# A change to a kernel

A Trainium2 kernel in raw Bass. Each change is traced through the code before it is run; then its result is given, and at the end why.

## The inputs

From the reference program:

~~~python
D_MODEL = 4096
BATCH = 1
SEQ = 256
DEPTH = 1
MLA_HEADS = 16
Q_LORA_RANK = 1024
KV_LORA_RANK = 512
QK_NOPE_DIM = 128
QK_ROPE_DIM = 64
QK_HEAD_DIM = QK_NOPE_DIM + QK_ROPE_DIM
V_HEAD_DIM = 128
MLA_WIDTH = MLA_HEADS * V_HEAD_DIM
ROPE_THETA = 10000.0
Q_BLOCK = 128
DIL_GROUPS = ((128, 1), (512, 4), (2048, 16))
N_DIL_GROUPS = 3
DSWA_HEADS_PER_GROUP = 8
DSWA_HEADS = N_DIL_GROUPS * DSWA_HEADS_PER_GROUP
DSWA_HEAD_DIM = 128
DSWA_QKV_WIDTH = DSWA_HEADS * DSWA_HEAD_DIM
DSWA_WIDTH = DSWA_HEADS_PER_GROUP * DSWA_HEAD_DIM
REL_BUCKETS = 32
REL_MAX_DISTANCE = 1024
DEEPNORM_ALPHA = (2.0 * DEPTH) ** 0.25
DEEPNORM_BETA = (8.0 * DEPTH) ** -0.25
LN_EPS = 1e-5
RMS_EPS = 1e-6
NEG_INF = -1e30
IN_SPLITS = (
    Q_LORA_RANK,
    KV_LORA_RANK + QK_ROPE_DIM,
    DSWA_QKV_WIDTH,
    DSWA_QKV_WIDTH,
    DSWA_QKV_WIDTH,
    MLA_WIDTH,
    DSWA_WIDTH,
    D_MODEL,
    D_MODEL,
)
IN_WIDTH = sum(IN_SPLITS)
DSWA_V_START = IN_OFFSETS[3]
~~~

## The kernel

This version passes the check below. Parts that the changes do not touch are left out, as marked.

~~~python
import numpy as np
from contextlib import ExitStack, contextmanager
import concourse.bass as bass
from concourse import mybir
F32 = mybir.dt.float32
F32R = mybir.dt.float32r
ALU = mybir.AluOpType
ACT = mybir.ActivationFunctionType
AX = mybir.AxisListType
P = 128
D = 4096
SEQ = 256
TT = SEQ // P
Q_RANK, KV_RANK = 1024, 512
# ... lines 15 to 18 left out
NG, GH = len(GROUPS), 8
# ... lines 20 to 27 left out
COL_DQ = COL_KVA + KV_RANK + ROPE
COL_DK = COL_DQ + QKV_W
COL_DV = COL_DK + QKV_W
COL_GM = COL_DV + QKV_W
COL_GD = COL_GM + MLA_W
# ... lines 33 to 37 left out
PITCH = 768
CW = 512
# ... lines 40 to 44 left out
KT = D // P
QUAD = CW // HD
UNIT_Q = 2 * QHD
KV_PAIRS, OTHER_PAIRS, GATE_PAIRS = 6, 4, 7
PAIRS = KV_PAIRS + OTHER_PAIRS + GATE_PAIRS
QUADS = KT // 2
BLOCK_COLS = [COL_DK + CW * n for n in range(2 * KV_PAIRS)] + [COL_DQ + 4 * CW, COL_DQ + 5 * CW, COL_GD, COL_GD + CW] \
    + [COL_GM + CW, COL_GM + 2 * CW, COL_GM + 3 * CW, COL_RD + 7 * CW] \
    + [COL_RM + CW * n for n in range(8)] + [COL_RD + CW * n for n in range(1, 7)]
# ... lines 54 to 62 stand in the diff
    return (0, 2)[g] if g < 2 else (g - NQ + 1) % HIS
def hi_user_before(g):
    users = [n for n in range(max(0, g - 2 * HIS), g) if hi_buffer(n) == hi_buffer(g)]
    return users[-1] if users else None
def sevens_before(g):
    return sum(is_seven(n) for n in range(g))
def splits_before(g):
    return g + sevens_before(g)
def pair_loads(p):
    return [(0, 2, BLOCK_COLS[2 * p])] if BLOCK_COLS[2 * p + 1] == BLOCK_COLS[2 * p] + CW else \
# ... lines 73 to 78 stand in the diff
    return (1, 2) if p == KV_PAIRS + OTHER_PAIRS - 1 else (1, 2, 4)
def gated_before(p):
    return sum(len(gated_pieces(n)) for n in range(p))
def positions():
    t, p = np.meshgrid(np.arange(TT), np.arange(P), indexing="ij")
    return TT * p + t
# ... lines 85 to 149 left out
SEC = {s.name: s for s in SECTIONS}
# ... lines 151 to 159 left out
def slots_of(section):
    n = 0
    for ci, c in enumerate(section.chunks):
# ... lines 163 to 165 left out
class Steps:
    def __init__(self, engine, sem):
        self.engine, self.sem, self.n, self.i, self.per = engine, sem, 0, None, 0
    def enter(self, i, per):
        self.i, self.per, self.base = i, per, self.n
    def leave(self, turns_):
        if self.i is not None:
            assert self.n - self.base == self.per, (self.sem, self.n - self.base)
            self.n = self.base + self.per * turns_
            self.i = None
    def done(self, ins):
        ins.then_inc(self.sem, 1)
        self.n += 1
    def wait(self):
# ... lines 180 to 186 stand in the diff
ROWS = ROWS_LO + 3
def z_piece_of(k):
    return [n for n, end in enumerate(Z_CUTS[1:]) if k < end][0]
def bias_dmas(head):
    return TT if head < QUAD else 1
def bias_arrivals(head):
    return 16 * sum(bias_dmas(n) for n in range(head + 1) if n % 2 == head % 2)
def program(nc, x, emb_g, emb_b, rel_bias, w_in, qa_g, w_qb, kva_g, w_kvb, w_om, w_od, w_out, ln_g, ln_b, out):
    ident_c = nc.inline_tensor(np.eye(P, dtype=np.float32), name="identity_const").ap()
    rope_c = nc.inline_tensor(rope_table(), name="rope_const").ap()
    bucket_c = nc.inline_tensor(bucket_table(), name="bucket_const").ap()
# ... lines 198 to 203 stand in the diff
        base = (nc.sbuf_base + 31) // 32 * 32
# ... lines 205 to 213 stand in the diff
        oper_lo = sb("oper_lo", OPER + 32 * K, [P, KT, SEQ], F32R)
        w_raw = sb("w_raw", RINGS, [P, RING, 2 * CW])
        w_hi = sb("w_hi", RINGS + 16 * K, [P, RING, 2 * CW], F32R)
        w_lo = sb("w_lo", RINGS + 32 * K, [P, RING, 2 * CW], F32R)
        x_sb = sb("x_sb", R_A, [P, TT, D])
        am_hi = sb("am_hi", R_A, [P, MLA_HEADS, SEQ], F32R)
        am_lo = sb("am_lo", R_A + 16 * K, [P, MLA_HEADS, SEQ], F32R)
        resid = sb("resid", R_A, [P, TT, D])
        bucket_sb = sb("bucket_sb", R_B, [BUCKETS + NG, ROWLEN])
# ... lines 223 to 237 stand in the diff
        b_hi = sb("b_hi", R_B, [P, GH, SEQ], F32R)
        b_lo = sb("b_lo", R_B + 8 * K, [P, GH, SEQ], F32R)
        ln_g_row = sb("ln_g_row", R_B, [P, D])
        h_val = sb("h_val", R_C, [P, 4, SEQ])
        gm_sb = sb("gm_sb", R_C, [P, TT, MLA_W])
        gm_sig = sb("gm_sig", R_A, [P, 3, TT, CW])
        kva_hi = sb("kva_hi", R_C + 16 * K, [P, KV_RANK // P, SEQ], F32R)
        kva_lo = sb("kva_lo", R_C + 20 * K, [P, KV_RANK // P, SEQ], F32R)
        qa_sb = sb("qa_sb", R_C + 24 * K, [P, TT, Q_RANK])
        q_nope = sb("q_nope", R_C + 24 * K, [P, TT, 2, NOPE])
        q_rope = sb("q_rope", R_C + 26 * K, [P, TT, 2, ROPE])
        v_sb = sb("v_sb", R_C + 27 * K, [P, TT, 2, HD])
        qn_hi = sb("qn_hi", R_C + 29 * K, [P, 2, SEQ], F32R)
        a_sb = sb("a_sb", R_C, [P, TT, CW])
        dv_sb = sb("dv_sb", R_C + 4 * K, [P, TT, CW])
        dqT = sb("dqT", R_C + 8 * K, [P, QUAD, SEQ])
        dkT = sb("dkT", R_C + 12 * K, [P, QUAD, SEQ])
        o_sb = sb("o_sb", R_C + 16 * K, [P, NG, TT, QUAD, HD])
# ... lines 256 to 304 left out
        def sem(name):
            return ctx.enter_context(nc.semaphore(name))
        w_loaded = [sem(f"w_loaded{n}") for n in range(RING)]
        w_hi_ready, w_lo_ready, slot_done, acc_free = (sem(n) for n in ("w_hi_ready", "w_lo_ready", "slot_done", "acc_free"))
        x_loaded = [sem(f"x_loaded{n}") for n in range(XPARTS)]
        consts_loaded, bias_in = sem("consts_loaded"), sem("bias_in")
        vector_step, pool_step, sqrt_ready, var_ready = (sem(n) for n in ("vector_step", "pool_step", "sqrt_ready", "var_ready"))
        gains_ps, gains_ready = sem("gains_ps"), sem("gains_ready")
        z_ready, hT_ps, hT_hi, hT_val, hT_lo = (sem(n) for n in ("z_ready", "hT_ps", "hT_hi", "hT_val", "hT_lo"))
        rows_ps, rows_ready, rows_ready2, rows_stored = (sem(n) for n in ("rows_ps", "rows_ready", "rows_ready2", "rows_stored"))
        sumsq_ready, normed, nT_ps, nT_hi, nT_val, nT_lo = (sem(n) for n in ("sumsq_ready", "normed", "nT_ps", "nT_hi", "nT_val", "nT_lo"))
        kpe_roped, kpe_ps, kpe_hi_ready, kpe_lo_ready = (sem(n) for n in ("kpe_roped", "kpe_ps", "kpe_hi_ready", "kpe_lo_ready"))
        gate_sig, gm_loaded, gm_gated = sem("gate_sig"), sem("gm_loaded"), sem("gm_gated")
        (q_evac, q_roped, qnT_ps, qpT_ps, knT_ps, qn_hi_ready, qp_hi_ready, kn_hi_ready, qk_lo_ready, scores, negmax, probs_ready,
         probsT_ps, probsT0, probsT1, o_ps, gated_ready, gT_ps, am_hi_ready, am_lo_ready) = (
            sem(n) for n in ("q_evac", "q_roped", "qnT_ps", "qpT_ps", "knT_ps", "qn_hi_ready", "qp_hi_ready", "kn_hi_ready",
                             "qk_lo_ready", "scores", "negmax", "probs_ready", "probsT_ps", "probsT0", "probsT1", "o_ps",
                             "gated_ready", "gT_ps", "am_hi_ready", "am_lo_ready"))
        (dT_ps, dTA_ready, dTB_ready, dscores, dnegmax, dprobs_ready, dprobsT_ps, dprobsT_ready, do_ps, do_ready,
         mdiff_ready, mexp_ready, mix_ready, bT_ps, b_hi_ready, b_lo_ready) = (
            sem(n) for n in ("dT_ps", "dTA_ready", "dTB_ready", "dscores", "dnegmax", "dprobs_ready", "dprobsT_ps",
                             "dprobsT_ready", "do_ps", "do_ready", "mdiff_ready", "mexp_ready", "mix_ready", "bT_ps",
                             "b_hi_ready", "b_lo_ready"))
        dk_loaded, dv_loaded, dq_loaded, gd_loaded, ym_stored = (
            sem(n) for n in ("dk_loaded", "dv_loaded", "dq_loaded", "gd_loaded", "ym_stored"))
        sig_m_loaded, ym_loaded = ([sem(f"{name}{n}") for n in range(2)] for name in ("sig_m_loaded", "ym_loaded"))
        bias_loaded = [sem(f"bias_loaded{n}") for n in range(2)]
        (r_sig, merged, mT_ps, m_hi, m_lo, h_done, ln_zeroed, ln_raw_loaded, ln_hi, ln_lo,
         last_ps, last_taken, shift_ready, shift_ps, shift_rows_ready, offsets_ps, y_done, stored) = (
            sem(n) for n in ("r_sig", "merged", "mT_ps", "m_hi", "m_lo", "h_done",
# ... lines 335 to 340 stand in the diff
                             "quad_done", "p1_out", "u_done", "c_done", "c_gated", "blocks_stored", "fourth_stored", "raw_free",
                             "sig_d_loaded"))
        emb_loaded, x_again, ln_g_loaded = ([sem(f"{name}{n}") for n in range(2)] for name in ("emb_loaded", "x_again", "ln_g_loaded"))
        x_rows = x[0].rearrange("(p t) d -> p t d", t=TT)
        out_rows = out[0].rearrange("(p t) d -> p t d", t=TT)
        weights = {"in": w_in[0], "qb": w_qb[0], "kvb": w_kvb[0], "om": w_om[0], "od": w_od[0], "out": w_out[0]}
        left = {"h": (oper_hi, oper_lo), "qa": (qa_hi, qa_lo), "kva": (kva_hi, kva_lo), "am": (am_hi, am_lo),
                "b": (b_hi, b_lo)}
        block = ctx.enter_context(nc.Block())
        def tok(t):
            return slice(t * P, (t + 1) * P)
        def offsets(t, n):
            return (acc[0][:, 0, :], acc[0][:, 1, :], bA[:, :], bB[:, :], bC[:, :], acc[1][:, 0, :], acc[1][:, 1, :])[(t * LAST_BLOCKS + n) % 7]
        def store(engine, t, first, n):
            cols = slice(first * CW, (first + n) * CW)
            engine.wait_ge(y_done, t * LAST_BLOCKS + first + n)
# ... lines 357 to 386 left out
        def _(sp):
            for n in range(XPARTS):
                cols = slice(n * D // XPARTS, (n + 1) * D // XPARTS)
                sp.dma_start(x_sb[:, :, cols], x_rows[:, :, cols]).then_inc(x_loaded[n], 16)
            sp.wait_ge(x_loaded[XPARTS - 4], 16)
            def quad_loads():
                for g in range(NQ):
                    p, q = g // QUADS, g % QUADS
                    if g == 0:
# ... lines 396 to 401 stand in the diff
                        sp.wait_ge(raw_free, g - RAWS - (g - RAWS) // QUADS)
                    for i, n, col in pair_loads(p):
                        rows = w_in[0][2 * q * P:(2 * q + 2) * P, col:col + n * CW]
                        sp.dma_start(q_raw[g % RAWS].rearrange("p (a i) n -> p a (i n)", a=2)[:, :, i * CW:(i + n) * CW],
                                     rows.rearrange("(a p) n -> p a n", p=P)).then_inc(q_loaded[g % RAWS], 16)
                sp.wait_ge(quad_done, NQ - 2)
            for s in SECTIONS:
                if s.name == "gates":
                    quad_loads()
                with turns(nc, sp, s) as i:
                    first = [c.col if i is None else sp.snap(i * c.per + c.col) for c in s.chunks]
                    bare = [m for c, _, j, m in slots_of(s) if i is not None and j == 0 and c.col == 0]
                    for c, ci, j, n in slots_of(s):
                        if n not in bare:
                            wait_before_rewrite(sp, w_lo_ready, s, i, n + 1 if n + 1 in bare else n)
                        if s.name == "gates" and n == 3:
                            sp.wait_ge(quad_done, NQ - 1)
# ... lines 419 to 421 left out
                        sp.dma_start(ring, cols.rearrange("(a p) n -> p a n", p=P)).then_inc(w_loaded[n % RING], 16)
            for piece in LAST_STORES[0::2]:
                store(sp, *piece)
            sp.wait_ge(stored, 16 * len(LAST_STORES))
        @block.tensor
        def _(pe):
            def product(s, i, c, ci, j, n):
                if j == 0 and (i is not None or s.chunk0 + ci >= 2):
                    pe.wait_ge(acc_free, at(i, s.per_chunk, s.chunk0 + ci - 1))
                pe.wait_ge(w_lo_ready, at(i, s.per_slot, s.slot0 + n + 1))
                hi, lo = left[c.left]
                result = acc[(s.chunk0 + ci) % 2]
                for a in range(c.kt):
                    k = j * c.kt + a
                    first, last = k == 0, k == c.slots * c.kt - 1
# ... lines 437 to 444 left out
            def three(y, hi, lo, wh, wl, start, stop):
                pe.matmul(y, hi, wh, start=start, stop=False)
                pe.matmul(y, hi, wl, start=False, stop=False)
                return pe.matmul(y, lo, wh, start=False, stop=stop)
            def direct_quad(p, q):
                g = p * QUADS + q
                raw_lo, hi = q_low[g % RAWS], q_hi[hi_buffer(g)]
                banks = direct_banks(p)
                pe.wait_ge(q_lo_ready, splits_before(g + 1))
                if q:
# ... lines 455 to 457 left out
                    ins.then_inc(raw_free, 1)
# ... lines 459 to 462 left out
                    ins.then_inc(quad_done, 1)
                    return
                for i in range(2):
                    for t in range(TT):
                        if q == 0 and p:
                            if i == 0 and t == 0:
                                pe.wait_ge(p1_out, p)
                            else:
                                pe.wait_ge(u_done, 4 * (p - 1) + (1 if i == 0 else 2 if t == 0 else 4))
                        for a in range(2):
                            k = 2 * q + a
                            ins = three(banks[2 * i + t], oper_hi[:, k, tok(t)], oper_lo[:, k, tok(t)], hi[:, 2 * a + i, :],
                                        raw_lo[:, 2 * a + i, :], a == 0, False)
                ins.then_inc(quad_done, 1)
            def seven_quad(p, q):
                g, n = p * QUADS + q, SEVEN.index(q)
                raw_lo, hi = q_low[g % RAWS], q_hi[hi_buffer(g)]
                sum_lo = q_sum_low[sevens_before(g) % 2]
                first, last = n == 0, n == len(SEVEN) - 1
                p2, p3, p4, x = direct_banks(p)
                p1, p6, p7, p5 = mixed_banks(p)
                if p == 0 and first:
                    pe.wait_ge(acc_free, 4)
                    pe.wait_ge(t_lo_ready, len(SEVEN))
                elif first:
# ... lines 488 to 505 stand in the diff
                for p in range(PAIRS):
                    for q in range(QUADS):
                        if q in SEVEN:
                            seven_quad(p, q)
                        else:
                            direct_quad(p, q)
                pe.wait_ge(p1_out, PAIRS)
                pe.wait_ge(u_done, 4 * PAIRS)
            def last_slots(s, j0):
                for t in range(TT):
                    for j in range(j0, KT // 2):
                        if t == 0:
                            pe.wait_ge(w_lo_ready, s.slot0 + j + 1)
                        for a in range(2):
# ... lines 520 to 522 left out
                            pe.matmul(y, oper_hi[:, k, tok(t)], wh, start=False, stop=False)
# ... lines 524 to 573 left out
            def mla_side(step, unit1, head1, chunks):
                if step == 1:
                    pe.wait_ge(q_roped, unit1)
                    pe.wait_ge(acc_free, chunks)
# ... lines 578 to 621 left out
            def heads_T(g, i, free):
                pe.wait_ge(acc_free, free)
# ... lines 624 to 666 left out
            def side(s, i, c, ci, j):
# ... lines 668 to 681 left out
                elif c.side == "qa1":
                    if j == 6:
                        pe.wait_ge(normed, 2)
                        pe.wait_ge(c_done, 4 * PAIRS)
# ... lines 686 to 717 left out
            for s in SECTIONS:
                if s.name == "gates":
                    column_pairs()
                with turns(nc, pe, s) as i:
                    for c, ci, j, n in slots_of(s):
# ... lines 723 to 727 left out
                        if s.name == "unit0" and j == 0:
                            pe.wait_ge(nT_lo, (Q_RANK + KV_RANK) // P)
# ... lines 730 to 741 left out
            def shift_to_rows(t):
                pe.wait_ge(shift_ready, t + 1)
                pe.transpose(bD[0:ROWS, tok(t)], shift_cols[:, t, 0:ROWS], ident).then_inc(shift_ps, 1)
# ... lines 745 to 763 left out
        def _(act):
# ... lines 765 to 791 left out
            def t_high(n):
                act.wait_ge(t_made, n + 1)
                act.activation(t_hi[:, n, :, :], t_val[:, :, :], ACT.Copy).then_inc(t_hi_ready, 1)
            def quad_high(g):
                r, h = g % RAWS, hi_buffer(g)
                if hi_user_before(g) is not None:
                    act.wait_ge(quad_done, hi_user_before(g) + 1)
                elif g:
# ... lines 800 to 810 stand in the diff
                if p:
                    act.wait_ge(fourth_stored, 16 * p)
                    act.wait_ge(blocks_stored, 32 * p)
                act.activation(c_sb[0], mixed_banks(p)[0], ACT.Copy).then_inc(p1_out, 1)
            def gate_pair(p):
                for n in gated_pieces(p):
                    c = {1: c_sb[3], 2: c_sb[2], 4: c_first[:, :, :]}[n]
                    act.wait_ge(c_done, 4 * p + n)
                    act.activation(c, c, ACT.Sigmoid).then_inc(c_gated, 1)
            def column_pairs():
                for g in range(NQ):
                    p, q = g // QUADS, g % QUADS
# ... lines 823 to 827 left out
                first_product_out(PAIRS - 1)
                act.wait_ge(quad_done, NQ - 1)
# ... lines 830 to 884 left out
            def side(s, i, c, ci, j, n):
# ... lines 886 to 890 left out
                elif c.side == "qa0" and j == 2:
# ... lines 892 to 894 left out
                elif c.side == "kva1":
                    if j == 1:
                        act.wait_ge(acc_free, 3)
                        sums_of_squares(kva_sb, KV_RANK, 0)
                    if j == 3:
                        root(2)
                    if j in (6, 7):
                        norm_val(2 * KT + Q_RANK // P, j - 6, j - 6)
                    if j == 8:
                        act.wait_ge(kpe_ps, 1)
# ... lines 905 to 911 stand in the diff
                    if 6 <= j < 10:
                        norm_val(2 * KT, j - 6, j - 4)
                    if j in (10, 12, 14):
                        k = (j - 10) // 2
                        act.wait_ge(gm_loaded, 48)
                        act.activation(gm_sig[:, k, :, :], gm_sb[:, :, (k + 1) * CW:(k + 2) * CW], ACT.Sigmoid).then_inc(gate_sig, 1)
# ... lines 918 to 966 left out
            for si, s in enumerate(SECTIONS):
                if s.name == "gates":
                    column_pairs()
                with turns(nc, act, s) as i:
                    for c, ci, j, n in slots_of(s):
                        side(s, i, c, ci, j, n)
                        if s.name == "gates" and n + AHEAD == RING - 1:
                            act.wait_ge(fourth_stored, 16 * PAIRS)
                        if chunk_ahead(si, n + AHEAD):
                            split_hi(s, i, chunk_ahead(si, n + AHEAD), n + AHEAD)
            for t in range(TT):
# ... lines 978 to 980 left out
                act.activation(shift_rows[:, tok(t)], bD[0:ROWS, tok(t)], ACT.Copy).then_inc(shift_rows_ready, 1)
# ... lines 982 to 984 left out
        def _(dve):
            steps = Steps(dve, vector_step)
            def split_lo(s, i, c, n):
# ... lines 988 to 990 left out
                dve.tensor_tensor(w_lo[:, n % RING, 0:w], w_raw[:, n % RING, 0:w], w_hi[:, n % RING, 0:w].bitcast(F32),
                                  ALU.subtract).then_inc(w_lo_ready, 1)
# ... lines 993 to 1004 left out
            def aggregate(partials):
# ... lines 1006 to 1009 left out
                dve.tensor_scalar(stat[:, 0:2], pair[:, :, 1], 1.0, LN_EPS, ALU.mult, ALU.add).then_inc(var_ready, 1)
                dve.tensor_copy(stat[:, 4:6], pair[:, :, 0])
            def hT_pair(b):
                k, v = 2 * b, h_val[:, 2 * b % 4:2 * b % 4 + 2, :]
                dve.wait_ge(hT_val, k + 2)
                dve.tensor_copy(oper_hi[:, k:k + 2, :], v).then_inc(hT_hi, 2)
                dve.wait_ge(hT_hi, k + 2)
                dve.tensor_tensor(oper_lo[:, k:k + 2, :], v, oper_hi[:, k:k + 2, :].bitcast(F32), ALU.subtract).then_inc(hT_lo, 2)
            def evacuate(s, i, n, pieces):
# ... lines 1019 to 1021 left out
                ins.then_inc(acc_free, 1)
            def t_values(n):
                k = 2 * SEVEN[n]
                count = 4 * n
                if n == 0:
                    dve.wait_ge(hT_lo, KT)
                dve.tensor_tensor(h_pair[:, :, :], oper_hi[:, k:k + 2, :].bitcast(F32), oper_lo[:, k:k + 2, :].bitcast(F32),
                                  ALU.add).then_inc(t_step, 1)
# ... lines 1030 to 1039 stand in the diff
            def t_low(n):
                dve.wait_ge(t_hi_ready, n + 1)
                dve.tensor_tensor(t_lo[:, n, :, :], t_val[:, :, :], t_hi[:, n, :, :].bitcast(F32), ALU.subtract).then_inc(t_lo_ready, 1)
# ... lines 1043 to 1061 stand in the diff
                    dve.wait_ge(q_hi_ready, splits_before(g) + 2)
                    dve.tensor_tensor(q_sum_low[m], q_sum[m], q_hi[h][:, 4:7, :].bitcast(F32), ALU.subtract).then_inc(q_lo_ready, 1)
            def mixed_out(p):
# ... lines 1065 to 1071 stand in the diff
                dve.tensor_tensor(c1, c1, p5, ALU.add).then_inc(u_done, 1)
                dve.tensor_tensor(c3, c2, p5, ALU.add).then_inc(u_done, 1)
            def direct_out(p):
                p2, p3, p4, x = direct_banks(p)
# ... lines 1076 to 1083 stand in the diff
                for g in range(NQ):
                    p, q = g // QUADS, g % QUADS
                    sums_late = p > 0 and q == SEVEN[0] + 1
                    if g + 1 < NQ and is_seven(g + 1) and not sums_late:
                        quad_sums(g + 1)
                    if p and q == 2:
# ... lines 1090 to 1095 left out
                    if g == 1:
                        dve.wait_ge(slot_done, SEC["start"].per_slot)
                        dve.tensor_copy(qa_sb[:, :, CW:2 * CW], acc[1][:, :, :]).then_inc(acc_free, 1)
                mixed_out(PAIRS - 1)
# ... lines 1100 to 1103 left out
            def scale_latent(src, width, event, part):
                if part == 0:
                    dve.wait_ge(sumsq_ready, TT * event)
                    dve.tensor_scalar(stat[:, 0:2], stat[:, 4:6], 1.0 / width, RMS_EPS, ALU.mult, ALU.add).then_inc(var_ready, 1)
# ... lines 1108 to 1113 left out
            def norm_split(hi, lo, b, event):
                for a in range(2):
                    k, v = 2 * b + a, n_val[:, (2 * event + a) % 4, :]
                    dve.wait_ge(nT_val, 2 * event + a + 1)
                    dve.tensor_copy(hi[:, k, :], v).then_inc(nT_hi, 1)
                    dve.wait_ge(nT_hi, 2 * event + a + 1)
                    dve.tensor_tensor(lo[:, k, :], v, hi[:, k, :].bitcast(F32), ALU.subtract).then_inc(nT_lo, 1)
            def silu(dst, src, sigmoids):
                dve.wait_ge(gate_sig, sigmoids)
                dve.tensor_tensor(dst, dst, src, ALU.mult).then_inc(acc_free, 1)
            def mla_side(step, unit1, head1, gate, am_h, am_l):
# ... lines 1125 to 1157 left out
                elif step == 7:
                    dve.wait_ge(am_hi_ready, unit1)
                    dve.tensor_tensor(am_l, bA[:, :].rearrange("p (a b) -> p a b", a=2), am_h.bitcast(F32),
                                      ALU.subtract).then_inc(am_lo_ready, 1)
            def evacuate_q(s, i, n):
# ... lines 1163 to 1166 left out
                dve.tensor_copy(q_rope, a[:, :, :, NOPE:QHD]).then_inc(acc_free, 1)
            def evacuate_kv(s, i, n):
# ... lines 1169 to 1173 left out
                ins.then_inc(acc_free, 1)
# ... lines 1175 to 1206 left out
            def side(s, i, c, ci, j, n):
# ... lines 1208 to 1222 left out
                elif c.side == "kva1":
# ... lines 1224 to 1230 left out
                    if j == 8:
                        dve.wait_ge(kpe_hi_ready, 1)
                        dve.tensor_tensor(kpeT[ROPE:P, :], bC[0:ROPE, 0:SEQ], kpeT[0:ROPE, :].bitcast(F32),
                                          ALU.subtract).then_inc(kpe_lo_ready, 1)
# ... lines 1235 to 1281 left out
                elif c.side == "rd0" and j == 0:
                    dve.wait_ge(r_sig, 1)
                    dve.sem_inc(acc_free, 1)
                elif c.side[:2] == "yd":
                    if j == 0:
# ... lines 1287 to 1291 left out
                        dve.tensor_tensor(sig_d, prev[:, :, :], sig_d, ALU.mult).then_inc(acc_free, 1)
                        dve.wait_ge(ym_loaded[block % 2], 16 * (block // 2 + 1))
                        dve.wait_ge(acc_free, free1)
                        dve.tensor_tensor(y, y, sig_d, ALU.add).then_inc(merged, 1)
                    if j in (2, 3):
                        k = merged_tiles(i, c, j)
                        dve.wait_ge(m_hi, 2 * merge_block(i, c) + j - 1)
                        dve.tensor_tensor(oper_lo[:, k, :], BK[j - 2][:, :].rearrange("p (a b) -> p a b", a=2),
                                          oper_hi[:, k, :].bitcast(F32), ALU.subtract).then_inc(m_lo, 1)
# ... lines 1301 to 1314 left out
                elif c.side == "fin6" and j in (7, 9, 11, 13):
# ... lines 1316 to 1318 left out
                    dve.tensor_tensor(lo, ln_raw[ROWS_LO:ROWS, cols], lo.bitcast(F32), ALU.subtract).then_inc(ln_lo, 1)
# ... lines 1320 to 1333 left out
            def residual(s, i, n, block0, prev):
# ... lines 1335 to 1339 left out
                dve.scalar_tensor_tensor(out=y, in0=y, scalar=ALPHA, in1=prev[:, :, :], op0=ALU.mult,
                                         op1=ALU.add).then_inc(acc_free, 1)
                dve.wait_ge(acc_free, at(i, blocks, SEC["out0"].chunk0 + block0 + 1))
# ... lines 1343 to 1351 left out
            def gated_out(s, i, n, m, prev):
                wait_slot_done(dve, s, i, n - 1)
                dve.wait_ge(sig_m_loaded[m % 2], at(i, 32, 16 * (m // 2 + 1)))
                dve.tensor_tensor(stage[m % 2], prev[:, :, :], stage[m % 2], ALU.mult).then_inc(acc_free, 1)
            def merge_groups(s, i, j):
# ... lines 1357 to 1393 left out
                elif j in (8, 9):
                    dve.wait_ge(b_hi_ready, at(i, 2, j - 7))
                    heads = bass.ds(i * QUAD + 2 * (j - 8), 2)
                    dve.tensor_tensor(b_lo[:, heads, :], BK[j - 8][:, :].rearrange("p (a b) -> p a b", a=2),
                                      b_hi[:, heads, :].bitcast(F32), ALU.subtract).then_inc(b_lo_ready, 1)
            def z_block(n):
                cols = slice(Z_CUTS[n] * P, Z_CUTS[n + 1] * P)
                for t in range(TT):
                    dve.tensor_scalar(x_sb[:, t, cols], x_sb[:, t, cols], stat[:, 4 + t:5 + t],
                                      stat[:, 6 + t:7 + t], ALU.subtract, ALU.mult).then_inc(z_ready, 1)
# ... lines 1404 to 1433 left out
            last = LAST_BLOCKS - 1
            def last_stats(t):
# ... lines 1436 to 1440 left out
                dve.scalar_tensor_tensor(out=y, in0=y, scalar=ALPHA, in1=acc[1][:, t, :], op0=ALU.mult,
                                         op1=ALU.add).then_inc(last_taken, 1)
# ... lines 1443 to 1447 left out
                dve.tensor_scalar(stat[:, t:t + 1], pair[:, t, 1:2], 1.0, LN_EPS, ALU.mult, ALU.add).then_inc(var_ready, 1)
                steps.done(dve.tensor_copy(stat[:, 4 + t:5 + t], pair[:, t, 0:1]))
            def last_root(t):
# ... lines 1451 to 1466 left out
                hi, lo = (shift_cols[:, t, :].rearrange("p (u v) -> p u v", u=2)[:, :, n] for n in range(2))
                steps.done(dve.tensor_copy(hi.bitcast(F32R), shift))
                steps.wait()
                dve.tensor_tensor(lo, shift, hi, ALU.subtract).then_inc(shift_ready, 1)
                cols = slice(last * CW, D)
                dve.wait_ge(ln_g_loaded[last % 2], 16 * (last // 2 + 1))
                steps.done(dve.tensor_tensor(resid[:, t, cols], resid[:, t, cols], ln_g_row[:, cols], ALU.mult))
            def finish(t, n):
                y = resid[:, t, n * CW:(n + 1) * CW]
                dve.wait_ge(offsets_ps, t * LAST_BLOCKS + n + 1)
                dve.scalar_tensor_tensor(out=y, in0=y, scalar=stat[:, 6 + t:7 + t], in1=offsets(t, n),
                                         op0=ALU.mult, op1=ALU.add).then_inc(y_done, 1)
# ... lines 1479 to 1489 left out
        def _(pool):
            steps = Steps(pool, pool_step)
            def rotate(v, tmp, done, shape):
# ... lines 1493 to 1504 left out
                pool.tensor_tensor(v, v, tmp, ALU.add).then_inc(done, 1)
            def load_bias(quad, head):
                g, h = head // QUAD, head % QUAD
                b = head % 2
                first = (g * GH + quad * QUAD + h) * PITCH
# ... lines 1510 to 1512 left out
                for t in range(TT if g == 0 else 1):
                    n = TT if g == 0 else 1
                    dst = bias_sb[:, b, t * SEQ:t * SEQ + n * P].rearrange("p (u k) -> p u k", u=n)
                    off = ROWLEN - 1 - ((n - t) * NDL + 2 * (LEN - 1))
                    src = bass.AP(tensor=bias_rows_d.tensor, offset=first + off, ap=[[1, P], [NDL, n], [1, P]])
                    pool.dma_start(dst, src).then_inc(bias_loaded[b], 16)
            pool.wait_ge(rows_ready, 1)
            pool.wait_ge(rows_ready2, 1)
            pool.wait_ge(bias_in, 64)
# ... lines 1522 to 1528 stand in the diff
                        pool.wait_ge(c_gated, gated_before(p) + n + 1)
# ... lines 1530 to 1535 stand in the diff
            for k in range(3):
                pool.dma_start(gm_sb[:, :, (k + 1) * CW:(k + 2) * CW], blocks_d[GM_BLOCK + k]).then_inc(gm_loaded, 16)
            pool.wait_ge(rows_stored, 16)
            shape = [P, TT, 2, ROPE]
            for n, (turns_, chunks0) in enumerate(((None, SEC["unit0"].chunk0 + 1), (6, SEC["mla"].chunk0 + 1), (None, SEC["mla7"].chunk0 + 1))):
                def one(i):
                    pool.wait_ge(acc_free, at(i, 2, chunks0))
# ... lines 1543 to 1554 left out
            def store_gated(n):
                pool.wait_ge(acc_free, SEC["dswa"].chunk0 + SEC["dswa"].per_chunk * (n // 4) + n % 4 + 2)
# ... lines 1557 to 1599 left out
            first = SEC["out0"].slot0
# ... lines 1601 to 1604 left out
            for n in range(D // CW):
                cols = slice(n * CW, (n + 1) * CW)
                pool.wait_ge(slot_done, first + (KT // 2) * n)
# ... lines 1608 to 1610 left out
                for row, vec in enumerate((emb_g, emb_b)):
                    pool.dma_start(emb_rows[n % 2][:, row, :], vec[cols].rearrange("(a n) -> a n", a=1).broadcast_to([P, CW])
                                   ).then_inc(emb_loaded[n % 2], 16)
                pool.wait_ge(slot_done, first + (KT // 2) * n + 3)
                pool.dma_start(ln_g_row[:, cols], ln_g[0:1, cols].broadcast_to([P, CW])).then_inc(ln_g_loaded[n % 2], 16)
                if n == 2:
                    pool.wait_ge(ln_zeroed, 1)
                    for at_ in (0, ROWS_LO):
                        pool.dma_start(ln_raw[at_:at_ + 2, :], ln_g[0:1, :].broadcast_to([2, D])).then_inc(ln_raw_loaded, 16)
                        pool.dma_start(ln_raw[at_ + 2:at_ + 3, :], ln_b[0:1, :]).then_inc(ln_raw_loaded, 16)
def kernel(x, emb_ln_g, emb_ln_b, rel_bias, w_in, q_a_norm_g, w_q_b, kv_a_norm_g, w_kv_b, w_o_mla, w_o_dswa, w_out,
# ... lines 1622 to 1628 stand in the diff
    arrays, args = {}, []
    for name, value in given.items():
        a = np.ascontiguousarray(value)
        arrays[f"in_{name}"] = a
        args.append(nc.dram_tensor(f"in_{name}", a.shape, mybir.dt.from_np(a.dtype), kind="ExternalInput").ap())
    out = nc.dram_tensor("out_h", (1, SEQ, D), F32, kind="ExternalOutput").ap()
    program(nc, *args, out)
    return run(nc, [arrays], core_ids=[0]).results[0]["out_h"]
~~~

## The check

Each version is built for the chip and then run in the instruction-level simulator with its race detector on. The run must end, and the outputs must be finite and agree with the reference within bounds. A version can fail by a data race, a semaphore race, a deadlock, NaN or inf, wrong values, a read of memory that it has not written, or a refusal by the build. The simulator fills memory that was never written with NaN and refuses most reads of bytes that still belong to an earlier tile. The race detector takes semaphore waits and drains, with what follows from them, as order. Queue order serves between TensorE's matmuls and transposes, except in the row-tile case below; on another engine it does not order a compute instruction's write after an earlier compute instruction's read, whatever the distance. It also counts as data races, when nothing orders them, two engines on one PSUM bank and 32-partition quadrant, reads included; two matmuls from different row tiles of one tiling mode into one bank and quadrant; and two Pool instructions in which different Q7 cores both read or both write the same 16 partitions, the cores being counted from each operand's start partition. A wait on an engine's compute instruction covers its earlier compute instructions. Most reads of SBUF or PSUM bytes last written under another tensor's name are refused, padding included.

## Change 1, to the kernel above

~~~diff
--- before.py
+++ after.py
@@ -54,9 +54,10 @@
 K_BLOCK, V_BLOCK, DQ_BLOCK, GD_BLOCK, GM_BLOCK, RM_BLOCK = 0, KV_PAIRS, 2 * KV_PAIRS, 2 * KV_PAIRS + 2, 2 * KV_PAIRS + 4, 2 * KV_PAIRS + 8
 RD_BLOCKS = [None] + [RM_BLOCK + 7 + n for n in range(1, 7)] + [GM_BLOCK + 3]
 QUADS = KT // 2
-SEVEN = (2, 4, 5, 7, 8, 10, 11, 13, 14)
+SEVEN = (2, 4, 5, 7, 9, 11, 13, 14)
 NQ = PAIRS * QUADS
-RAWS, HIS = 4, 3
+RAWS, HIS = 6, 3
+QA_RAW = RAWS - 1
 def is_seven(g):
     return g % QUADS in SEVEN
 def hi_buffer(g):
@@ -73,6 +74,8 @@
         [(i, 1, BLOCK_COLS[2 * p + i]) for i in range(2)]
 def quad_arrivals(g):
     return 16 * sum(len(pair_loads(n // QUADS)) for n in range(g % RAWS, g + 1, RAWS))
+def first_sums(g):
+    return 16 * sum(is_seven(n) for n in range(g % RAWS, g + 1, RAWS))
 def gated_pieces(p):
     if p < KV_PAIRS + OTHER_PAIRS - 1:
         return ()
@@ -180,7 +183,7 @@
         self.engine.wait_ge(self.sem, at(self.i, self.per, self.n))
 VECTOR_STEPS = {"mla": 3, "dswa": 37, "out": 8}
 POOL_STEPS = {"mla": 2}
-T_STEPS = (("qa0", 5), ("qa0", 8), ("qa0", 11), ("qa0", 14), ("kva0", 3), ("kva0", 6), ("kva0", 9), ("kva0", 12), ("kva1", 12))
+T_STEPS = (("qa0", 5), ("qa0", 8), ("qa0", 11), ("qa0", 14), ("kva0", 4), ("kva0", 8), ("kva0", 12), ("kva1", 12))
 LAST_BLOCKS = D // CW
 LAST_STORES = tuple((t, first, n) for t in range(TT) for first, n in ((0, 1), (1, 2), (3, 2), (5, 2), (7, 1)))
 ROWS_LO = 32
@@ -198,6 +201,7 @@
     group_c = nc.inline_tensor(np.repeat(np.eye(NG, dtype=np.float32), GH, axis=1), name="group_const").ap()
     blocks_d = nc.dram_tensor("pair_blocks", (2 * PAIRS, P, TT, CW), F32).ap()
     gated_mla_d = nc.dram_tensor("gated_mla", (D // CW, P, TT, CW), F32).ap()
+    qa_d = nc.dram_tensor("latent_queries", (P, TT, Q_RANK), F32).ap()
     bias_rows_d = nc.dram_tensor("bias_rows", (NG * GH, PITCH), F32).ap()
     with ExitStack() as ctx:
         K = 1024
@@ -205,9 +209,10 @@
         OPER = base
         RINGS = OPER + 64 * K
         R_A = RINGS + 48 * K
-        R_B = R_A + 40 * K
+        R_B = R_A + 36 * K
         R_C = R_B + 16 * K
-        SMALL = R_C + 32 * K
+        R_D = R_C + 32 * K
+        SMALL = R_D + 8 * K
         def sb(name, at_, shape, dt=F32):
             return nc.alloc_sbuf_tensor_at(name, shape, dt, offset=at_).ap()
         oper_hi = sb("oper_hi", OPER, [P, KT, SEQ], F32R)
@@ -223,15 +228,15 @@
         rowsb = sb("rowsb", R_B + 4 * K, [NG * GH, PITCH])
         relb = sb("relb", R_B + 8 * K, [BUCKETS + NG, NG * GH])
         t_hi = sb("t_hi", R_A, [P, len(SEVEN), 4, P], F32R)
-        t_lo = sb("t_lo", R_A + 18 * K, [P, len(SEVEN), 4, P], F32R)
-        h_pair = sb("h_pair", R_A + 36 * K, [P, 2, SEQ])
-        t_val = sb("t_val", R_A + 38 * K, [P, 4, P])
-        q_raw = [sb(f"q_raw{n}", at_, [P, 4, CW]) for n, at_ in enumerate((R_B, R_B + 8 * K, RINGS + 32 * K, RINGS + 40 * K))]
-        q_low = [sb(f"q_low{n}", at_, [P, 4, CW], F32R) for n, at_ in enumerate((R_B, R_B + 8 * K, RINGS + 32 * K, RINGS + 40 * K))]
+        t_lo = sb("t_lo", R_A + 16 * K, [P, len(SEVEN), 4, P], F32R)
+        h_pair = sb("h_pair", R_A + 32 * K, [P, 2, SEQ])
+        t_val = sb("t_val", R_A + 34 * K, [P, 4, P])
+        q_raw = [sb(f"q_raw{n}", at_, [P, 4, CW]) for n, at_ in enumerate((R_B, R_B + 8 * K, RINGS + 32 * K, RINGS + 40 * K, R_D, R_C + 24 * K))]
+        q_low = [sb(f"q_low{n}", at_, [P, 4, CW], F32R) for n, at_ in enumerate((R_B, R_B + 8 * K, RINGS + 32 * K, RINGS + 40 * K, R_D, R_C + 24 * K))]
         q_hi = [sb(f"q_hi{n}", at_, [P, 7, CW], F32R) for n, at_ in enumerate((R_C, RINGS, RINGS + 14 * K))]
-        q_sum = [sb(f"q_sum{n}", R_C + 32 * K + 3328 + n * 6 * K, [P, 3, CW]) for n in range(2)]
-        q_sum_low = [sb(f"q_sum_low{n}", R_C + 32 * K + 3328 + n * 6 * K, [P, 3, CW], F32R) for n in range(2)]
-        c_first = sb("c_first", R_A + 36 * K, [P, 2, CW])
+        q_sum = [sb(f"q_sum{n}", SMALL + 3328 + n * 6 * K, [P, 3, CW]) for n in range(2)]
+        q_sum_low = [sb(f"q_sum_low{n}", SMALL + 3328 + n * 6 * K, [P, 3, CW], F32R) for n in range(2)]
+        c_first = sb("c_first", R_A + 32 * K, [P, 2, CW])
         c_sb = [c_first[:, 0, :], c_first[:, 1, :], sb("c_third", R_C + 14 * K, [P, CW]), sb("c_fourth", RINGS + 28 * K, [P, CW])]
         qa_hi = sb("qa_hi", R_B, [P, Q_RANK // P, SEQ], F32R)
         qa_lo = sb("qa_lo", R_B + 8 * K, [P, Q_RANK // P, SEQ], F32R)
@@ -335,6 +340,8 @@
                              "ln_zeroed", "ln_raw_loaded", "ln_hi", "ln_lo", "last_ps", "last_taken", "shift_ready", "shift_ps",
                              "shift_rows_ready", "offsets_ps", "y_done", "stored"))
         q_loaded = [sem(f"q_loaded{n}") for n in range(RAWS)]
+        qa_stored, qa_loaded = sem("qa_stored"), sem("qa_loaded")
+        s1_made = [sem(f"s1_made{n}") for n in range(RAWS)]
         (t_step, t_made, t_hi_ready, t_lo_ready, sum_step, sums_ready, q_hi_ready, q_lo_ready, quad_done, p1_out, u_done, c_done,
          c_gated, blocks_stored, fourth_stored, raw_free, sig_d_loaded) = (
             sem(n) for n in ("t_step", "t_made", "t_hi_ready", "t_lo_ready", "sum_step", "sums_ready", "q_hi_ready", "q_lo_ready",
@@ -396,6 +403,8 @@
                         sp.wait_ge(rows_stored, 16)
                     elif g in (2, 3):
                         sp.wait_ge(slot_done, SEC["start"].per_slot - (2 if g == 2 else 0))
+                    elif g == QA_RAW:
+                        sp.wait_ge(qa_stored, 16)
                     elif g >= RAWS and (g - RAWS) % QUADS == 0:
                         sp.wait_ge(quad_done, g - RAWS + 1)
                     elif g >= RAWS:
@@ -488,18 +497,18 @@
                     pe.wait_ge(c_done, 4 * p)
                 k1, k2 = 2 * q, 2 * q + 1
                 pe.wait_ge(q_lo_ready, splits_before(g) + 1)
-                four = ((p1, oper_hi[:, k1, tok(0)], oper_lo[:, k1, tok(0)]), (p3, oper_hi[:, k2, tok(1)], oper_lo[:, k2, tok(1)]),
+                four = ((p1, oper_hi[:, k1, tok(0)], oper_lo[:, k1, tok(0)]), (p5, t_hi[:, n, 0, :], t_lo[:, n, 0, :]),
                         (p2, oper_hi[:, k2, tok(0)], oper_lo[:, k2, tok(0)]), (p4, t_hi[:, n, 3, :], t_lo[:, n, 3, :]))
                 for m, (y, b_hi_, b_lo_) in enumerate(four):
-                    ins = pe.matmul(y, b_hi_, raw_lo[:, m, :], start=m == 0 and first, stop=False)
+                    ins = pe.matmul(y, b_hi_, raw_lo[:, m, :], start=m < 2 and first, stop=False)
                 ins.then_inc(raw_free, 1)
                 for m, (y, b_hi_, b_lo_) in enumerate(four):
                     pe.matmul(y, b_hi_, hi[:, m, :], start=False, stop=False)
-                    pe.matmul(y, b_lo_, hi[:, m, :], start=False, stop=m == 0 and last)
+                    pe.matmul(y, b_lo_, hi[:, m, :], start=False, stop=m < 2 and last)
                 pe.wait_ge(q_lo_ready, splits_before(g) + 2)
-                three(p5, t_hi[:, n, 0, :], t_lo[:, n, 0, :], hi[:, 4, :], sum_lo[:, 0, :], first, last)
+                three(p6, t_hi[:, n, 2, :], t_lo[:, n, 2, :], hi[:, 4, :], sum_lo[:, 0, :], first, last)
                 three(p7, t_hi[:, n, 1, :], t_lo[:, n, 1, :], hi[:, 5, :], sum_lo[:, 1, :], first, last)
-                three(p6, t_hi[:, n, 2, :], t_lo[:, n, 2, :], hi[:, 6, :], sum_lo[:, 2, :], first, last).then_inc(quad_done, 1)
+                three(p3, oper_hi[:, k2, tok(1)], oper_lo[:, k2, tok(1)], hi[:, 6, :], sum_lo[:, 2, :], False, False).then_inc(quad_done, 1)
             def column_pairs():
                 pe.wait_ge(nT_val, KV_RANK // P)
                 pe.wait_ge(kpe_lo_ready, 1)
@@ -800,11 +809,12 @@
                     act.wait_ge(w_lo_ready, SEC["start"].per_slot)
                     act.wait_ge(slot_done, SEC["start"].per_slot - 1)
                 if is_seven(g):
-                    act.wait_ge(sums_ready, sevens_before(g) + 1)
+                    act.wait_ge(s1_made[r], first_sums(g))
                 else:
                     act.wait_ge(q_loaded[r], quad_arrivals(g))
                 act.activation(q_hi[h][:, 0:4, :], q_raw[r][:, :, :], ACT.Copy).then_inc(q_hi_ready, 1)
                 if is_seven(g):
+                    act.wait_ge(sums_ready, sevens_before(g) + 1)
                     act.activation(q_hi[h][:, 4:7, :], q_sum[sevens_before(g) % 2][:, :, :], ACT.Copy).then_inc(q_hi_ready, 1)
             def first_product_out(p):
                 act.wait_ge(quad_done, p * QUADS + QUADS - 1)
@@ -905,7 +915,7 @@
                         act.activation(kpeT[0:ROPE, :], bC[0:ROPE, 0:SEQ], ACT.Copy).then_inc(kpe_hi_ready, 1)
                 elif c.side == "qa1":
                     if j == 1:
-                        act.wait_ge(acc_free, 4)
+                        act.wait_ge(qa_loaded, 16)
                         sums_of_squares(qa_sb, Q_RANK, 1)
                     if j == 3:
                         root(3)
@@ -1030,10 +1040,10 @@
                 b11, b12, b21, b22 = (h_pair[:, a, tok(t)] for a in range(2) for t in range(TT))
                 t1, t3, t2, t4 = (t_val[:, m, :] for m in range(4))
                 dve.wait_ge(t_step, count + 1)
-                dve.tensor_tensor(t1, b11, b12, ALU.subtract).then_inc(t_step, 1)
+                dve.tensor_tensor(t1, b12, b11, ALU.subtract).then_inc(t_step, 1)
                 dve.tensor_tensor(t3, b22, b12, ALU.subtract)
                 dve.wait_ge(t_step, count + 2)
-                dve.tensor_tensor(t2, b22, t1, ALU.add).then_inc(t_step, 1)
+                dve.tensor_tensor(t2, b22, t1, ALU.subtract).then_inc(t_step, 1)
                 dve.wait_ge(t_step, count + 3)
                 dve.tensor_tensor(t4, b21, t2, ALU.subtract).then_inc(t_made, 1)
                 dve.sem_inc(t_step, 1)
@@ -1043,19 +1053,19 @@
             def quad_sums(g):
                 r, m = g % RAWS, sevens_before(g)
                 raw, out_ = q_raw[r], q_sum[m % 2]
-                dve.wait_ge(q_loaded[r], quad_arrivals(g))
+                dve.wait_ge(s1_made[r], first_sums(g))
                 if m >= 2:
                     before = [n for n in range(g) if is_seven(n)][-2]
                     dve.wait_ge(quad_done, before + 1)
-                a21 = raw[:, 1:2, :].broadcast_to([P, 2, CW])
-                dve.tensor_tensor(out_[:, 0:2, :], a21, raw[:, 3::-3, :], ALU.add).then_inc(sum_step, 1)
-                dve.wait_ge(sum_step, 2 * m + 1)
-                dve.tensor_tensor(out_[:, 2, :], out_[:, 0, :], raw[:, 0, :], ALU.add).then_inc(sum_step, 1)
-                dve.wait_ge(sum_step, 2 * m + 2)
-                dve.tensor_tensor(raw[:, 1, :], out_[:, 2, :], raw[:, 2, :], ALU.add).then_inc(sums_ready, 1)
+                dve.tensor_tensor(out_[:, 0, :], raw[:, 1, :], raw[:, 0, :], ALU.subtract).then_inc(sum_step, 1)
+                dve.wait_ge(sum_step, m + 1)
+                s2 = out_[:, 0:1, :].broadcast_to([P, 2, CW])
+                dve.tensor_tensor(out_[:, 1:3, :], raw[:, 3:1:-1, :], s2, ALU.subtract).then_inc(sums_ready, 1)
             def quad_low(g):
                 r, h = g % RAWS, hi_buffer(g)
                 dve.wait_ge(q_hi_ready, splits_before(g) + 1)
+                if is_seven(g):
+                    dve.wait_ge(sums_ready, sevens_before(g) + 1)
                 dve.tensor_tensor(q_low[r], q_raw[r], q_hi[h][:, 0:4, :].bitcast(F32), ALU.subtract).then_inc(q_lo_ready, 1)
                 if is_seven(g):
                     m = sevens_before(g) % 2
@@ -1065,7 +1075,7 @@
                 p1, p6, p7, p5 = mixed_banks(p)
                 c0, c1, c2, c3 = c_sb
                 dve.wait_ge(p1_out, p + 1)
-                dve.tensor_tensor(c1, c0, p6, ALU.subtract).then_inc(u_done, 1)
+                dve.tensor_tensor(c1, c0, p6, ALU.add).then_inc(u_done, 1)
                 dve.wait_ge(u_done, 4 * p + 1)
                 dve.tensor_tensor(c2, c1, p7, ALU.add).then_inc(u_done, 1)
                 dve.wait_ge(u_done, 4 * p + 2)
@@ -1076,8 +1086,8 @@
                 c0, c1, c2, c3 = c_sb
                 dve.wait_ge(quad_done, (p + 1) * QUADS)
                 dve.wait_ge(u_done, 4 * (p + 1))
-                dve.tensor_tensor(c3, x, c3, ALU.subtract).then_inc(c_done, 1)
-                dve.tensor_tensor(c2, p4, c2, ALU.subtract).then_inc(c_done, 1)
+                dve.tensor_tensor(c3, x, c3, ALU.add).then_inc(c_done, 1)
+                dve.tensor_tensor(c2, p4, c2, ALU.add).then_inc(c_done, 1)
                 dve.tensor_tensor(c0, p2, c0, ALU.add).then_inc(c_done, 1)
                 dve.tensor_tensor(c1, p3, c1, ALU.add).then_inc(c_done, 1)
             def column_pairs():
@@ -1522,7 +1532,13 @@
             pool.dma_start(bias_rows_d[:, 0:ROWLEN], rowsb[:, 0:ROWLEN]).then_inc(rows_stored, 16)
             pool.wait_ge(normed, 1)
             rotate(kva_sb[:, :, KV_RANK:KV_RANK + ROPE], ropet, kpe_roped, None)
-            for p in range(PAIRS):
+            def first_sum(g):
+                raw = q_raw[g % RAWS]
+                pool.wait_ge(q_loaded[g % RAWS], quad_arrivals(g))
+                p, q = g // QUADS, g % QUADS
+                below = w_in[0][(2 * q + 1) * P:(2 * q + 2) * P, BLOCK_COLS[2 * p + 1]:BLOCK_COLS[2 * p + 1] + CW]
+                pool.dma_start(raw[:, 1, :], below, accum_op=ALU.add).then_inc(s1_made[g % RAWS], 16)
+            def store_pair(p):
                 dst = blocks_d[2 * p:2 * p + 2].rearrange("i p t n -> p i t n")
                 for n, (piece, c) in enumerate(((dst[:, 1, 1, :], c_sb[3]), (dst[:, 1, 0, :], c_sb[2]), (dst[:, 0, :, :], c_first[:, :, :]))):
                     if (1, 2, 4)[n] in gated_pieces(p):
@@ -1530,6 +1546,18 @@
                     else:
                         pool.wait_ge(c_done, 4 * p + (1, 2, 4)[n])
                     pool.dma_start(piece, c).then_inc(blocks_stored if n else fourth_stored, 16)
+            for g in range(NQ):
+                if is_seven(g):
+                    first_sum(g)
+                if g == SEVEN[0]:
+                    pool.wait_ge(acc_free, 4)
+                    pool.dma_start(qa_d[:, :, :], qa_sb[:, :, :]).then_inc(qa_stored, 16)
+                if g >= QUADS and g % QUADS == SEVEN[4]:
+                    store_pair(g // QUADS - 1)
+            last_user = NQ - 1 - (NQ - 1 - QA_RAW) % RAWS
+            pool.wait_ge(raw_free, last_user - last_user // QUADS)
+            pool.dma_start(qa_sb[:, :, :], qa_d[:, :, :]).then_inc(qa_loaded, 16)
+            store_pair(PAIRS - 1)
             pool.wait_ge(fourth_stored, 16 * PAIRS)
             pool.wait_ge(blocks_stored, 32 * PAIRS)
             pool.wait_ge(quad_done, NQ)
@@ -1622,7 +1650,7 @@
            ln_g, ln_b):
     import concourse.bacc as bacc
     from concourse.bass_utils import run_bass_kernel_spmd as run
-    nc = bacc.Bacc("TRN2", target_bir_lowering=False, num_devices=1, dynamic_dma_scratch_size=8192)
+    nc = bacc.Bacc("TRN2", target_bir_lowering=False, num_devices=1, dynamic_dma_scratch_size=4096)
     given = {"x": x, "emb_ln_g": emb_ln_g, "emb_ln_b": emb_ln_b, "rel_bias": rel_bias, "w_in": w_in,
              "q_a_norm_g": q_a_norm_g, "w_q_b": w_q_b, "kv_a_norm_g": kv_a_norm_g, "w_kv_b": w_kv_b,
              "w_o_mla": w_o_mla, "w_o_dswa": w_o_dswa, "w_out": w_out, "ln_g": ln_g, "ln_b": ln_b}
~~~

### Trace

1. Hunks in order.
 - Constants: SEVEN goes from 9 to 8 quads; RAWS 4 to 6; QA_RAW = 5; `first_sums` is new; T_STEPS has 8 entries.
 - Memory: `qa_d` in DRAM. R_B moves to R_A+36K, R_D (8K) is new, SMALL follows it. t_hi, t_lo, h_pair, t_val, c_first and q_sum move; q_raw/q_low 4 sits at R_D and 5 at R_C+24K.
 - Semaphores: qa_stored, qa_loaded, s1_made[6].
 - SP: load 5 waits qa_stored.
 - PE: p5 joins the raw products; p3 moves to hi[6].
 - ACT: waits s1_made; the sums wait comes later; qa1 waits qa_loaded.
 - DVE: signs of T, the sums, an added wait in quad_low, signs on output.
 - Pool: `first_sum` accumulating DMAs, the qa round trip, `store_pair` moved.
 - Scratch 8192 to 4096.

2. Space, in bytes from address 0, taking the base as the scratch. Before: 8192 + 200·1024 + 3328 + 12288 = 228608. After: 4096 + 204·1024 + 3328 + 12288 = 228608. The partition has 229376, so the end is unchanged. Inside R_A: t_hi is 8·4·128·4 = 16K, t_lo 16K–32K, h_pair 32K–34K, t_val 34K–36K, c_first 32K–36K; x_sb and resid are 32K. All end at R_B. Tensors in the left-out allocation lines cannot be checked.

3. Does the algebra hold? raw is indexed 2a+i: raw0 = w(k1,i0) = A11, raw1 = w(k1,i1) = A21, raw2 = A12, raw3 = A22. `below` takes rows (2q+1)P and column block 2p+1, which is A22, so raw1 becomes S1 = A21+A22. DVE gives out0 = S1−A11 = S2. `raw[:, 3:1:-1, :]` is indices 3, 2, so out1 = A22−S2 = A11−A21 = S3 and out2 = A12−S2 = S4.

4. Left side: T1 = b12−b11 in t_val 0, T3 = b22−b12 in 1, T2 = b22−T1 in 2, and b21−T2 = −T4 in 3. PE pairs hi0 with B11 (P1), hi1 with T1 (P5), hi2 with B21 (P2), hi3 with −T4 (−P4), hi4 with T2 (P6), hi5 with T3 (P7), hi6 with B22 (P3). Outputs: c1 = P1+P6, c2 = c1+P7, then c1+P5 and c3 = c2+P5. Adding x, p4 (holding −P4), p2 and p3 gives C22, C21, C11 and C12. The signs agree with Winograd's form.

5. Accumulation flags. p1 and p5 get start for `m < 2 and first` and stop for m < 2 on the last. p2, p3 and p4 were started in the direct quad q = 0 with `a == 0`; p3 on hi[6] uses start False. q = 0 and q = 15 stay direct. The first write of p5 moves ahead by some matmuls, but it is still behind the printed `pe.wait_ge(c_done, 4 * p)`; c_done 4p follows mixed_out and direct_out of p−1. No flag is lost.

6. Can a raw buffer be refilled while in use? g = 6 waits quad_done 1. g = 7 waits raw_free 1, which is quad 1's. g = 23 has predecessor 17, and 17−1 = 16 equals increments for quads 1–15 and 17. The last, g = 271, waits 265−16 = 249. raw_free follows the matmuls on raw_lo, which waited for q_low, which followed ACT's read. The Pool accumulate precedes ACT through s1_made. Closed.

7. Counting s1_made: slot 2 holds g = 2, 8, 14; first_sums gives 16, 16, 32. Only 2 and 14 accumulate, matching the increments. Each accumulate waits `q_loaded[...] >= quad_arrivals(g)`, the full total for that slot, and a later one cannot issue until the slot was freed, so two never share a semaphore in flight. The Trainium skill places accumulating DMAs on GpSimd and warns that nothing holds their bytes between read and write; here no other writer touches raw1 in that span.

8. Does quad_low overwrite raw under quad_sums' reads on the same engine? The added `dve.wait_ge(sums_ready, sevens_before(g) + 1)` covers the second subtract, hence the first. The read of out_[0] waits sum_step m+1, one increment per seven. q_sum reuse waits for the second-last seven's quad_done: g = 14 waits for 11. The wait at DVE iteration 13 needs only work already issued.

9. ACT's first copy no longer waits for sums. It reads raw0–3, and DVE now writes only q_sum, so both only read; q_low's write waits q_hi_ready. The second copy waits sums_ready before reading q_sum. Fine.

10. Slot 5 overlays qa_sb (R_C+24K, 8K), and kva_lo ends there. Pool at g = 2 waits acc_free 4, which DVE raises at g = 1 with qa_sb's second half, then stores; SP's load 5 waits qa_stored 16. Could that cycle? DVE at g = 1 needs s1_made[2], issued by Pool before its acc_free wait, from load 2, which SP issues before 5. No cycle.

11. Reload: last_user = 271 − 266 % 6 = 269; raw_free 269−16 = 253 is that quad's own. qa_d is read without a direct qa_stored wait, yet Pool's first_sum(5) waits q_loaded[5], whose load followed SP's wait on qa_stored, so DRAM order follows. qa_sb is then written under its own name, and ACT waits qa_loaded.

12. Tail of the rings. Slots 0 to 5 end with g = 270, 271, 266, 267, 268, 269. Slots 2 and 3 under w_lo now finish earlier than before; ACT waits quad_done 271 before w_hi. Slots 0 and 1 under qa_hi are followed by PE transposes, whose completion covers the earlier matmuls. hi_buffer is unchanged and NQ is still 272.

13. Pool now interleaves stores: store_pair(p−1) at q = 9. c_done for p−1 comes from DVE early in pair p, not from later sums. For gated pairs Pool waits c_gated; the ACT call of gate_pair is in left-out lines. If it came after quad 11 it would need s1_made behind that wait; nothing printed shows this. ACT's first_product_out(p) waits stores that Pool issues at 16p+9, ahead of it.

14. T_STEPS has 8 entries as t_hi does, and PE waits `t_lo_ready, len(SEVEN)` = 8. The printed part of sums_late still names q = 3, before quad 4. Slot 4 at R_D is newly carved space, so its unguarded load at g = 4 meets no earlier tensor in the printed lines.

15. No fault follows from the printed lines. The riskiest new access is load 5 over qa_sb, closed by `sp.wait_ge(qa_stored, 16)` and the raw_free wait before reload. The remaining doubts are the hidden gate_pair position and the smaller descriptor scratch, for which the Trainium skill gives no per-DMA limit that these 256-row copies plainly exceed. The forecast is a pass.

Verdict before the run: it passes the check (chance of passing: 76 in 100).

### Result

The version passed the check. It also gave the right result on a Trainium2 chip.

## Why change 1 passed

A near version failed with a semaphore race:

~~~text
SemaphoreRace: Pool (I-20194) increments semaphore 215:s1_made0 from 96 to 112 and is not ordered after Activation (I-13523)'s wait for it >= 96, which can be met by Pool (I-20184) (incremented it to 96) and also by this update: on hardware the wait may pass after either.
~~~

From that version to this one (the hunks that bear on the fault; 10 others are left out):

~~~diff
--- before.py
+++ after.py
@@ -55,7 +55,8 @@
 RD_BLOCKS = [None] + [RM_BLOCK + 7 + n for n in range(1, 7)] + [GM_BLOCK + 3]
 QUADS = KT // 2
-SEVEN = (2, 4, 5, 7, 8, 10, 11, 13, 14)
+SEVEN = (2, 4, 5, 7, 9, 11, 13, 14)
 NQ = PAIRS * QUADS
-RAWS, HIS = 4, 3
+RAWS, HIS = 6, 3
+QA_RAW = RAWS - 1
 def is_seven(g):
     return g % QUADS in SEVEN
@@ -74,4 +75,6 @@
 def quad_arrivals(g):
     return 16 * sum(len(pair_loads(n // QUADS)) for n in range(g % RAWS, g + 1, RAWS))
+def first_sums(g):
+    return 16 * sum(is_seven(n) for n in range(g % RAWS, g + 1, RAWS))
 def gated_pieces(p):
     if p < KV_PAIRS + OTHER_PAIRS - 1:
@@ -336,5 +341,6 @@
                              "shift_rows_ready", "offsets_ps", "y_done", "stored"))
         q_loaded = [sem(f"q_loaded{n}") for n in range(RAWS)]
-        s1_made = [sem(f"s1_made{n}") for n in range(2)]
+        qa_stored, qa_loaded = sem("qa_stored"), sem("qa_loaded")
+        s1_made = [sem(f"s1_made{n}") for n in range(RAWS)]
         (t_step, t_made, t_hi_ready, t_lo_ready, sum_step, sums_ready, q_hi_ready, q_lo_ready, quad_done, p1_out, u_done, c_done,
          c_gated, blocks_stored, fourth_stored, raw_free, sig_d_loaded) = (
@@ -802,11 +810,10 @@
                     act.wait_ge(slot_done, SEC["start"].per_slot - 1)
                 if is_seven(g):
-                    m = sevens_before(g)
-                    act.wait_ge(s1_made[m % 2], 16 * (m // 2 + 1))
+                    act.wait_ge(s1_made[r], first_sums(g))
                 else:
                     act.wait_ge(q_loaded[r], quad_arrivals(g))
                 act.activation(q_hi[h][:, 0:4, :], q_raw[r][:, :, :], ACT.Copy).then_inc(q_hi_ready, 1)
                 if is_seven(g):
-                    act.wait_ge(sums_ready, m + 1)
+                    act.wait_ge(sums_ready, sevens_before(g) + 1)
                     act.activation(q_hi[h][:, 4:7, :], q_sum[sevens_before(g) % 2][:, :, :], ACT.Copy).then_inc(q_hi_ready, 1)
             def first_product_out(p):
@@ -1047,5 +1054,5 @@
                 r, m = g % RAWS, sevens_before(g)
                 raw, out_ = q_raw[r], q_sum[m % 2]
-                dve.wait_ge(s1_made[m % 2], 16 * (m // 2 + 1))
+                dve.wait_ge(s1_made[r], first_sums(g))
                 if m >= 2:
                     before = [n for n in range(g) if is_seven(n)][-2]
@@ -1527,7 +1534,9 @@
             rotate(kva_sb[:, :, KV_RANK:KV_RANK + ROPE], ropet, kpe_roped, None)
             def first_sum(g):
-                m = sevens_before(g)
+                raw = q_raw[g % RAWS]
                 pool.wait_ge(q_loaded[g % RAWS], quad_arrivals(g))
-                pool.dma_start(q_raw[g % RAWS][:, 1, :], q_raw[g % RAWS][:, 3, :], accum_op=ALU.add).then_inc(s1_made[m % 2], 16)
+                p, q = g // QUADS, g % QUADS
+                below = w_in[0][(2 * q + 1) * P:(2 * q + 2) * P, BLOCK_COLS[2 * p + 1]:BLOCK_COLS[2 * p + 1] + CW]
+                pool.dma_start(raw[:, 1, :], below, accum_op=ALU.add).then_inc(s1_made[g % RAWS], 16)
             def store_pair(p):
                 dst = blocks_d[2 * p:2 * p + 2].rearrange("i p t n -> p i t n")
~~~

The fragile place is the completion semaphore of the new accumulating DMA. The rule comes from the message: an increment must be ordered after every wait that it could also satisfy, or after the increments which that wait counts.

The near version used two semaphores, `s1_made[m % 2]`. Pool's raise of s1_made0 from 96 to 112 belongs to m = 12, and Activation's wait for 96 to m = 10. With the nine sevens that the diff prints for it, these are g = 23 and g = 20. With RAWS = 4, load 23 waits only for raw_free of quad 19, so nothing printed holds Pool until Activation has passed its wait for quad 20, or until the accumulate of m = 10 has completed.

Here the semaphore is `s1_made[g % RAWS]`, and both waits use `first_sums(g)`. A later accumulate on a slot first waits `q_loaded[g % RAWS]`. That load was issued after raw_free or quad_done of the slot's previous user, whose matmuls follow q_lo_ready, hence q_hi_ready, hence Activation's wait; `quad_low` comes after DVE's wait too. For slot 0, g = 30 waits through load 30 on quad 24, which is past quad 18. The DMA skill page gives the same practice: one semaphore per in-flight slot. The chip run was also right; no chip run of the near version is shown.

The trace in hindsight. Step 7 decided it, with step 6: "a later one cannot issue until the slot was freed" is the order that the near version lacked for its semaphores, which were not tied to the slots. It spoke of DMAs in flight; the link to Activation's wait is step 6's chain through q_low.

Three details prove false. Step 1 lists t_hi among the tensors that move: its line is unchanged, so relative to the base it stays at R_A and only shrinks. Step 2 says that all end at R_B: of the tensors it lists only t_val and c_first do, the others end below it. Step 12 puts slots 0 and 1 under qa_hi: slot 0 is under qa_hi, and slot 1, at R_B + 8 * K, is under qa_lo. Recounted and right: 228608 bytes, 249, 253, last user 269, store at q = 9.

Step 2 guessed that the base is the scratch size. Steps 6 (raw_free in direct quads), 12 (PE transposes) and 13 (place of `gate_pair`) rest on left-out lines. Step 15 named load 5 as the riskiest access; the near run points to s1_made instead.

The pass settles the doubts about `gate_pair` and the 4096-byte scratch for the simulator, and the chip run for that run on the chip.

To carry over. When a DMA's completion semaphore is shared by a rotation of buffers, check that each later increment is ordered after the earlier waits it could satisfy, or after the increments which those waits count. Compare the rotation's distance in quads with the number of raw buffers that throttle the producer.
